# A change to a kernel

A Trainium2 kernel in raw Bass. Each change is traced through the code before it is run; then its result is given, and at the end why.

## The inputs

From the reference program:

~~~python
D_MODEL = 1024
BATCH = 1
SEQ = 256
DEPTH = 2
N_MIXERS = 2
N_RET_LAYERS = (DEPTH + 1) // 2
N_CONV_LAYERS = DEPTH // 2
RET_HEADS = D_MODEL // 256
RET_QK_DIM = D_MODEL // RET_HEADS
RET_V_DIM = 2 * D_MODEL // RET_HEADS
RET_CHUNK = 128
ROPE_BASE = 10000.0
CONV_WIDTH = 31
FF_DIM = 7 * D_MODEL // 2
N_EXPERTS = 8
TOP_K = 2
EPS = 1e-6
kernel_name = "hybrid_retention_conformer_moe"
_drawn_inputs = setup_inputs
def setup_inputs(seed: int = 0) -> dict:
    key = jax.random.key(seed)
    ks = jax.random.split(key, 20)
    f32 = jnp.float32
    D, F, E = D_MODEL, FF_DIM, N_EXPERTS
    ret_in = 2 * RET_HEADS * RET_QK_DIM + 2 * RET_HEADS * RET_V_DIM
    ret_v = RET_HEADS * RET_V_DIM
    def nrm(k, shape, fan_in):
        return jax.random.normal(k, shape, f32) * (fan_in ** -0.5)
    def gain(k, shape):
        return 1.0 + 0.02 * jax.random.normal(k, shape, f32)
    def bias(k, shape):
        return 0.02 * jax.random.normal(k, shape, f32)
    return {
        "x": jax.random.normal(ks[0], (BATCH, SEQ, D), f32),
        "positions": jnp.broadcast_to(jnp.arange(SEQ, dtype=jnp.int32)[None, :], (BATCH, SEQ)),
        "norm_mix_g": gain(ks[1], (DEPTH, D)),
        "norm_ffn_g": gain(ks[2], (DEPTH, D)),
        "final_norm_g": gain(ks[3], (D,)),
        "ret_w_in": nrm(ks[4], (N_RET_LAYERS, D, ret_in), D),
        "ret_w_out": nrm(ks[5], (N_RET_LAYERS, ret_v, D), ret_v),
        "conv_w_pw1": nrm(ks[6], (N_CONV_LAYERS, D, 2 * D), D),
        "conv_b_pw1": bias(ks[7], (N_CONV_LAYERS, 2 * D)),
        "conv_w_dw": nrm(ks[8], (N_CONV_LAYERS, CONV_WIDTH, D), CONV_WIDTH),
        "conv_b_dw": bias(ks[9], (N_CONV_LAYERS, D)),
        "conv_ln_g": gain(ks[10], (N_CONV_LAYERS, D)),
        "conv_ln_b": bias(ks[11], (N_CONV_LAYERS, D)),
        "conv_w_pw2": nrm(ks[12], (N_CONV_LAYERS, D, D), D),
        "conv_b_pw2": bias(ks[13], (N_CONV_LAYERS, D)),
        "ffn_w_gu": nrm(ks[14], (N_RET_LAYERS, D, 2 * F), D),
        "ffn_w_down": nrm(ks[15], (N_RET_LAYERS, F, D), F),
        "moe_w_router": nrm(ks[16], (N_CONV_LAYERS, D, E), D),
        "moe_w_gu": nrm(ks[17], (N_CONV_LAYERS, E, D, 2 * F), D),
        "moe_w_down": nrm(ks[18], (N_CONV_LAYERS, E, F, D), F),
    }
def setup_inputs(seed=0):
    import zlib
    import numpy as np
    out = dict(_drawn_inputs(seed))
    spreads = {}
    factors = {'final_norm_g': 9.07,
     'conv_b_pw1': 3.942,
     'conv_ln_g': 2.844,
     'conv_ln_b': 6.661,
     'conv_b_pw2': 4.827}
    for name, (base, spread) in spreads.items():
        noise = np.random.default_rng([zlib.crc32(name.encode()), seed]).standard_normal(out[name].shape)
        drawn = base * np.exp(spread * noise) if base else spread * noise
        out[name] = __import__('jax').numpy.asarray(drawn.astype(out[name].dtype))
    for name, factor in factors.items():
        out[name] = (out[name] * factor).astype(out[name].dtype)
    return out
~~~

## The kernel

This version passes the check below. Parts that the changes do not touch are left out, as marked.

~~~python
import numpy as np
import concourse.bass as bass
from concourse import mybir
from contextlib import ExitStack
SEQ, D, P = 256, 1024, 128
TILES = SEQ // P
HEADS, DQK, DV = 4, 256, 512
FF, NE = 3584, 8
TAPS = 31
EPS = 1e-6
BANK = 512
DC = D // P
RAW, SPLIT = 6, 3
# ... lines 14 to 20 left out
B_MOE = B_PW2 + 4
# ... lines 22 to 26 left out
HALF = P // 2
# ... lines 28 to 37 left out
def trunk(nc, x, positions, norm_mix_g, norm_ffn_g, final_norm_g, ret_w_in, ret_w_out, conv_w_pw1,
# ... lines 39 to 41 left out
    ALU, ACT, AX = mybir.AluOpType, mybir.ActivationFunctionType, mybir.AxisListType
    ctx = ExitStack()
    with ctx:
        ctx.enter_context(nc.allow_non_contiguous_dma(reason="small vectors"))
        cursor = [(nc.sbuf_base + 63) // 64 * 64]
        def at(name, shape, dt, where=None):
            size = int(np.prod(shape[1:])) * 4
            off = cursor[0] if where is None else where
            if where is None:
                cursor[0] += (size + 63) // 64 * 64
            assert off + size <= nc.sbuf_usable_end, (name, off + size)
            return nc.alloc_sbuf_tensor_at(name, shape, dt, offset=off)
# ... lines 54 to 56 left out
        res = at("res", [P, TILES, D], f32)
# ... lines 58 to 65 left out
        ident, earlier, ones, iota, fold, share = (mats[:, i, :] for i in range(6))
# ... lines 67 to 73 left out
        rstd = at("rstd", [P, 2], f32)
# ... lines 75 to 126 left out
        hT32 = at("hT32", [P, DC, SEQ], f32, conv_at + 16384)
        m_at = conv_at + 24576
        yh = at("yh", [P, 2, D], f32r, m_at)
        yl = at("yl", [P, 2, D], f32r, m_at + 8192)
        spare = [at("spare0", [P, BLK], f32, m_at), at("spare1", [P, BLK], f32, conv_at + 8192),
                 at("spare2", [P, BLK], f32, m_at + 8192), at("spare3", [P, BLK], f32, conv_at + 16384)]
        ring = raw + spare
        onehot = at("onehot", [P, TILES, 2 * P], f32r, m_at + 16384)
        onehotT = at("onehotT", [P, 2, SEQ], f32r, m_at + 18432)
        identr = at("identr", [P, P], f32r, m_at + 20480)
        wr = at("wr", [P, DC, NE], f32, m_at + 20992)
        route = at("route", [P, NE * NE + 2 * NE], f32, m_at + 26048)
        perm = at("perm", [P, NE, NE], f32, m_at + 20992)
# ... lines 140 to 146 stand in the diff
        comb = at("comb", [P, TILES, NE + 1], f32, m_at + 23232)
        plan = at("plan", [P, 3, NE + 1], i32, m_at + 23360)
        planf = at("planf", [P, 6, NE], f32, m_at + 23488)
        slot = at("slot", [P, NE, 2 * TILES, 2], f32, m_at + 23680)
        zeros = at("zeros", [P, BANK], f32r, m_at + 24000)
        z_rows = nc.dram_tensor("z_rows", (SEQ + 1, D), f32, kind="Internal").ap()
        table = nc.dram_tensor("slot_table", (2 * NE * P, 1), f32, kind="Internal").ap()
        by_slot = table.rearrange("(p n) o -> p (n o)", p=P)
        xg = at("xg", [P, 4, D], f32, conv_at)
        fill = at("fill", [P, 2 * NE], f32, m_at + 21248)
# ... lines 157 to 163 stand in the diff
        address = at("address", [P, 2, TILES], i32, m_at + 21952)
        doubled = at("doubled", [P, NE, 2], f32, m_at + 22016)
        low = at("low", [P, NE, 2], f32, m_at + 22080)
        folded = at("folded", [P, NE, 2], f32, m_at + 22144)
# ... lines 168 to 171 left out
        acc = at("acc", [P, D], f32, m_at + 12288)
# ... lines 173 to 176 left out
        X = [xx[:, :, 0, :], xx[:, :, 1, :], xb0, xb1]
        bank = [ctx.enter_context(nc.psum_tensor(f"bank{i}", [P, BANK], f32)) for i in range(8)]
        def sem(name):
            return ctx.enter_context(nc.semaphore(name))
# ... lines 181 to 186 left out
        L = {n: sem(f"ld_{n}") for n in ("x0", "x1", "pos", "gain0", "gain1", "gain2", "gain3", "gain4", "mats", "ident",
# ... lines 188 to 190 left out
        rstd_done = sem("rstd_done")
# ... lines 192 to 195 left out
        zT_done = sem("zT_done")
# ... lines 197 to 215 left out
        res_done = sem("res_done")
# ... lines 217 to 247 left out
        hT32_done = sem("hT32_done")
        hT32b_done = sem("hT32b_done")
        lg_ps = sem("lg_ps")
        lg_max = sem("lg_max")
        ex_done = sem("ex_done")
        sel_done = sem("sel_done")
        rank_ps = sem("rank_ps")
        plan_done = sem("plan_done")
        moe_set = sem("moe_set")
# ... lines 257 to 260 left out
        onehot_done = sem("onehot_done")
# ... lines 262 to 275 left out
        rows2_in = sem("rows2_in")
        side_rows_in = sem("side_rows_in")
        gate1_out = sem("gate1_out")
# ... lines 279 to 286 stand in the diff
        order_done = sem("order_done")
        sorted_done = sem("sorted_done")
        side_onehot_done = sem("side_onehot_done")
# ... lines 290 to 307 left out
        dve_seq = sem("dve_seq")
# ... lines 309 to 313 left out
        DOWN = [[bank[4], bank[5]], [bank[6], bank[7]]]
# ... lines 315 to 321 left out
        SCAT_LAST = [bank[0], bank[2], bank[4], bank[5]]
# ... lines 323 to 334 left out
        def landings(block, six=0):
# ... lines 336 to 339 left out
            count = block // RAW + 1 + split_in_two
# ... lines 341 to 366 left out
        def _(sp):
            for t in range(TILES):
                sp.dma_start(res[:, t, :], x[0, t * P:(t + 1) * P, :]).then_inc(L[f"x{t}"], 16)
            def load(base, src, six=0):
# ... lines 371 to 373 left out
                if before >= 0:
                    sp.wait_ge(lo_done, before + 1 + 6 * six)
                elif place == RAW:
                    sp.wait_ge(lnb_ps, 1)
# ... lines 378 to 384 stand in the diff
                return w[half * 512:(half + 1) * 512, bass.ds(col, BANK)].rearrange("(c p) n -> p c n", p=P)
            def rows(w, row):
                return w[bass.ds(row, 256), :].rearrange("(c p) n -> p c n", p=P)
            for n in range(12):
                for half in range(2):
                    load(2 * n + half, cols(ret_w_in[0], half, n * BANK))
                if n == 0:
                    sp.dma_start(posi[:, :], positions[0].rearrange("(t p) -> p t", p=P)).then_inc(L["pos"], 16)
                    sp.dma_start(freq[:, :], c_freq.partition_broadcast(P)).then_inc(L["freq"], 16)
                    for i, w in enumerate((conv_b_dw, conv_ln_g, conv_ln_b)):
                        sp.dma_start(small[i * DC:(i + 1) * DC, :], w[0].rearrange("(c p) -> c p", p=P)).then_inc(L["small"], 16)
                    sp.dma_start(small[3 * DC:5 * DC, :], conv_b_pw1[0].rearrange("(c p) -> c p", p=P)).then_inc(L["small"], 16)
                    sp.dma_start(small[5 * DC:6 * DC, :], norm_ffn_g[1].rearrange("(c p) -> c p", p=P)).then_inc(L["small"], 16)
# ... lines 398 to 414 left out
            for b in range(8):
                q, half = b // 2, b % 2
                sp.wait_ge(lo_done, B_PW1 + b - RAW + 1)
# ... lines 418 to 443 left out
            sp.wait_ge(order_done, 1)
# ... lines 445 to 478 left out
            for t in range(TILES):
                for h in range(2):
                    sp.wait_ge(z_done, 16 + 2 * t + h + 1)
                    cols = slice(h * BANK, (h + 1) * BANK)
                    sp.dma_start(out[0, t * P:(t + 1) * P, cols], z[:, t, cols]).then_inc(out_done, 16)
            sp.wait_ge(out_done, 64)
        @block.gpsimd
        def _(pool):
# ... lines 487 to 490 left out
            def root(k):
                for t in range(TILES):
                    pool.wait_ge(ms_done, 2 * k + t + 1)
                    nc.gpsimd.tensor_tensor(rstd[:, t:t + 1], ms[:, t:t + 1], mhalf[:, 0:1], ALU.pow).then_inc(rstd_done, 1)
# ... lines 495 to 502 left out
            pool.wait_ge(z_done, 12)
            for g in range(GROUPS):
                nc.gpsimd.memset(phases[g][:, 0:PAD // 2], 0.0).then_inc(pad_set, 1)
# ... lines 506 to 512 stand in the diff
            nc.gpsimd.memset(tot[:, 2:3], 0.0).then_inc(scat_ps, 2)
            nc.gpsimd.memset(plan[:, 0:2, 0:1], 0).then_inc(moe_set, 1)
            pool.wait_ge(var_sb, 1)
            nc.gpsimd.tensor_tensor(lnv[:, 1, :], lnv[:, 0, :], mhalf[:, 0:2], ALU.pow).then_inc(lnr_done, 1)
            root(3)
            def build_onehot(dst, place):
                for h in range(2):
                    for n in range(2 * TILES):
                        at_ = n % 2 * P + h * HALF
                        last = nc.gpsimd.tensor_scalar(dst[:, n // 2, at_:at_ + HALF], iota[:, h * HALF:(h + 1) * HALF],
                                                       slot[:, place, n, h:h + 1], None, ALU.is_equal)
                return last
            seq = [0]
            def own(ins):
                seq[0] += 1
                ins.then_inc(pool_seq, 1)
                pool.wait_ge(pool_seq, seq[0])
# ... lines 530 to 535 left out
            for k in range(2):
                for t in range(TILES):
                    nc.gpsimd.indirect_dma_start(out=table, out_offset=bass.IndirectOffsetOnAxis(ap=address[:, k, t:t + 1], axis=0),
                                                 in_=token[:, t:t + 1], in_offset=None).then_inc(table_done, 16)
# ... lines 540 to 557 left out
            def later_plan():
# ... lines 559 to 565 left out
                nc.gpsimd.tensor_copy(plan[:, 0, 2:NE + 1], planf[:, 0, 1:NE]).then_inc(order_done, 1)
# ... lines 567 to 571 left out
            for h in range(2):
                nc.gpsimd.dma_start(flat[1][h * HALF:(h + 1) * HALF, :], by_slot[0:HALF, :]).then_inc(table_read, 16)
# ... lines 574 to 583 left out
            for place in range(1, SIDE):
# ... lines 585 to 594 left out
                build_onehot(onehot, place).then_inc(onehot_done, 1)
# ... lines 596 to 602 left out
        def _(act):
            seq = [0]
            def own(ins):
                seq[0] += 1
                ins.then_inc(act_seq, 1)
                act.wait_ge(act_seq, seq[0])
            act.dma_start(mats[:, 0, :], c_mats[:, 0, :]).then_inc(L["ident"], 16)
            act.dma_start(gains[0:1, 0, :], norm_mix_g[0:1, :]).then_inc(L["gain0"], 16)
            act.dma_start(mats[:, 1:6, :], c_mats[:, 1:6, :]).then_inc(L["mats"], 16)
            def squares(k, tiles=range(TILES)):
                for t in tiles:
                    if k == 0:
# ... lines 615 to 621 stand in the diff
                base, six = absolute(base, six)
                place = home(base, six)
                act.wait_ge(landed_in[place], 16 * landings(base, six) + 16 * six)
                if base >= SPLIT:
                    act.wait_ge(whi_read, base - SPLIT + 1 + 6 * six)
                    act.wait_ge(lo_done, base - SPLIT + 1 + 6 * six)
                nc.scalar.activation(whi[base % SPLIT][:, :], ring[place][:, :], ACT.Copy).then_inc(hi_done, 1)
            def xh_evac(k, tiles=range(TILES)):
                for t in tiles:
                    for q in range(2):
                        act.wait_ge(zT_done, 4 * k + 2 * t + q + 1)
                        nc.scalar.activation(xh[:, 4 * q:4 * q + 4, t, :],
                                             bank[2 * t + q][:, :].rearrange("p (c n) -> p c n", c=4),
                                             ACT.Copy).then_inc(xh_done, 1)
# ... lines 636 to 650 left out
            for n in range(1, 12):
                hi(2 * n)
                hi(2 * n + 1)
                if n == 1:
                    act.wait_ge(small_ps, 1)
                    nc.scalar.activation(smallT[:, :], bank[4][:, 256:304], ACT.Copy).then_inc(small_sb, 1)
                    nc.scalar.activation(wdwT[:, :], bank[4][:, 0:248], ACT.Copy).then_inc(small_sb, 1)
# ... lines 658 to 665 left out
            for h in range(HEADS):
                act.wait_ge(qkT_done, 2 * h + 1)
                nc.scalar.activation(qT[:, 2 * h:2 * h + 2, :], bank[QKT[2 * h]][:, :].rearrange("p (c n) -> p c n", c=2),
                                     ACT.Copy).then_inc(qTc, 1)
# ... lines 670 to 675 left out
            def oTh_evac(h):
                for t in range(TILES):
                    act.wait_ge(oT_ps, 2 * h + t + 1)
                    nc.scalar.activation(oTh[:, 4 * h:4 * h + 4, t * P:(t + 1) * P],
                                         bank[6 + t][:, :].rearrange("p (c n) -> p c n", c=4), ACT.Copy).then_inc(oTh_done, 1)
# ... lines 681 to 702 left out
            def silu(s, before, tiles, scaled=False):
# ... lines 704 to 706 left out
                for t in range(tiles):
                    if scaled:
                        act.wait_ge(rstd_done, 4)
# ... lines 710 to 758 left out
            act.dma_start(wr[:, :, :], moe_w_router[0].rearrange("(c p) e -> p c e", p=P)).then_inc(L["wr"], 16)
            act.dma_start(route[:, :], c_route.partition_broadcast(P)).then_inc(L["route"], 16)
# ... lines 761 to 825 left out
            for t in range(TILES):
                act.wait_ge(lnr_done, 1)
                nc.scalar.activation(diag[:, t, :], ident, ACT.Copy, scale=lnv[:, 1, t:t + 1]).then_inc(lnd_done, 1)
            for c in range(DC):
                act.wait_ge(yn_done, c + 1)
                own(nc.scalar.activation(y[:, c, :], y[:, c, :], ACT.Silu, bias=smallT[:, 2 * DC + c:2 * DC + c + 1],
                                         scale=smallT[:, DC + c:DC + c + 1]))
                nc.scalar.activation(xh[:, c, :, :], y[:, c, :].rearrange("p (t n) -> p t n", t=TILES), ACT.Copy).then_inc(vh_done, 1)
# ... lines 834 to 854 stand in the diff
            nc.scalar.activation(warm[:, 0:1], smallT[:, 0:1], ACT.Silu)
            act.wait_ge(zn_done, 2)
            for t in range(TILES):
                act.dma_start(z_rows[t * P:(t + 1) * P, :], z[:, t, :]).then_inc(z_stored, 16)
            def xh_gathered(e, banks=bank):
                for q in range(2):
                    act.wait_ge(gather_ps, 2 * e + q + 1)
                    nc.scalar.activation(xh[:, 4 * q:4 * q + 4, 0, :], banks[q][:, :].rearrange("p (c n) -> p c n", c=4),
                                         ACT.Copy).then_inc(xeh_done, 1)
# ... lines 864 to 869 left out
            def ohT_evac(e, tiles):
                act.wait_ge(ohT_ps, e + 1)
                nc.scalar.activation(onehotT[:, 0:tiles, :],
                                     bank[6][:, 0:tiles * SEQ].rearrange("p (s n) -> p s n", s=tiles),
                                     ACT.Copy).then_inc(ohT_done, 1)
            def y_hi(used):
                act.wait_ge(pe_done, used)
                for n in range(2):
                    nc.scalar.activation(yh[:, 0, n * BANK:(n + 1) * BANK], DOWN[0][n][:, :], ACT.Copy).then_inc(yh_done, 1)
# ... lines 879 to 909 left out
            def gate_out(s, before):
# ... lines 911 to 913 left out
                nc.scalar.activation(gate_in, bank[0][:, :], ACT.Copy).then_inc(silu_done, 1)
            def up_out(before):
                act.wait_ge(pe_done, before)
                nc.scalar.activation(up_in, bank[2][:, :], ACT.Copy).then_inc(hid_done, 1)
# ... lines 918 to 921 left out
            def hidT_hi(s):
                act.wait_ge(hid_done, 2 * s)
                nc.scalar.activation(hT[:, :, 0, HALF:P], hidT, ACT.Copy).then_inc(hTh_done, 1)
# ... lines 925 to 950 left out
            def side_gates_out(before):
                act.wait_ge(pe_done, before)
                nc.scalar.activation(side_hid[:, 1, :], SIDE_BANKS[1][:, :], ACT.Copy).then_inc(gate1_out, 1)
# ... lines 954 to 963 left out
            def hidden_hi(s, kind):
                if kind == FEW:
                    act.wait_ge(hid_done, hids(s))
                    nc.scalar.activation(hT[:, :, 0, HALF:P], hidT, ACT.Copy).then_inc(hTh_done, 1)
                else:
                    hTh_evac(s, 1)
            def gates(s, before, kind):
                act.wait_ge(pe_done, before)
                act.wait_ge(hid_done, hids(s))
                if kind == FEW:
                    act.wait_ge(hT_ps, 2 * s)
                    nc.scalar.activation(gate_in, bank[0][:, :], ACT.Copy).then_inc(silu_done, 1)
                else:
                    nc.scalar.activation(sgate[:, 0, :], bank[0][:, :], ACT.Silu).then_inc(silu_done, 3)
            def ups(s, before, kind):
                if kind == FEW:
                    up_out(before)
                    act.wait_ge(hT_ps, 2 * s + 1)
                    nc.scalar.activation(gate_sum, halves_of(bank[0])[0], ACT.Copy).then_inc(silu_done, 1)
# ... lines 983 to 988 left out
            def turned(s, kind):
                if kind == FEW:
# ... lines 991 to 993 left out
                    nc.scalar.activation(up_sum, halves_of(bank[2])[0], ACT.Copy).then_inc(hid_done, 1)
# ... lines 995 to 1035 left out
            def side_y_hi():
                act.wait_ge(side_done, 1)
                act.wait_ge(tile1_free, 2 * MAINS)
                for n in range(2):
                    nc.scalar.activation(yh[:, 0, n * BANK:(n + 1) * BANK], SIDE_DOWN[0][n][:, :], ACT.Copy).then_inc(yh_done, 1)
                nc.scalar.activation(yh[:, 1, :], acc[:, :], ACT.Copy).then_inc(side_yh_done, 1)
# ... lines 1042 to 1047 left out
                with act.Fori(1, 3) as j:
                    plain_step(s + 4 + j, kind, six + j)
                hidden_hi(s + STEPS, kind)
            def main_onehotT_out(i):
# ... lines 1052 to 1057 stand in the diff
                if part == 0:
                    few_front(e)
                for i in steps_of(part):
                    few_step(e, i)
# ... lines 1062 to 1121 left out
            nc.scalar.activation(onehotT[:, 0, :], bank[5][:, 0:SEQ], ACT.Copy).then_inc(ohT_done, 1)
            act.wait_ge(side_ohT_ps, 1)
            nc.scalar.activation(side_onehotT[:, :, :], bank[4][:, :].rearrange("p (s n) -> p s n", s=2),
                                 ACT.Copy).then_inc(side_ohT_done, 1)
            act.wait_ge(side_gather_ps, 1)
            for q in range(4):
                for t, xb in enumerate((xb0, xb1)):
                    nc.scalar.activation(xb[:, 2 * q:2 * q + 2, 0:P], SIDE_ROWS[q][:, :, t, :],
                                         ACT.Copy).then_inc(side_xh_done, 1)
# ... lines 1131 to 1154 left out
            for n in range(2):
                nc.scalar.activation(last_yh[:, n * BANK:(n + 1) * BANK], DOWN[0][n][:, :], ACT.Copy).then_inc(yh_done, 1)
            squares(4)
        @block.vector
        def _(dve):
            seq = [0]
            def own(ins):
                seq[0] += 1
                ins.then_inc(dve_seq, 1)
                dve.wait_ge(dve_seq, seq[0])
            def lo(base, six=0):
# ... lines 1166 to 1169 left out
                nc.vector.tensor_tensor(wlo[base % SPLIT][:, :], ring[home(base, six)][:, :],
                                        whi[base % SPLIT][:, :].bitcast(f32), ALU.subtract).then_inc(lo_done, 1)
# ... lines 1172 to 1174 left out
            def normalise(k, t, halves=(0, 1)):
                dve.wait_ge(L[f"gain{k}"], 16)
                dve.wait_ge(rstd_done, 2 * k + t + 1)
                for h in halves:
                    cols = slice(h * BANK, (h + 1) * BANK)
# ... lines 1180 to 1195 left out
            def normalise_first(t):
                dve.wait_ge(gain_ps, 1)
                dve.wait_ge(rstd_done, t + 1)
                for h in range(2):
                    cols = slice(h * BANK, (h + 1) * BANK)
# ... lines 1201 to 1268 left out
            def head(h):
# ... lines 1270 to 1278 left out
                for t in range(TILES):
                    m = 2 * h + t
                    nc.vector.scalar_tensor_tensor(o[:, h, t, :], bank[OB[h] + t][:, :], mv[:, m, 0:1], sg[:, h, t, :],
                                                   ALU.subtract, ALU.mult).then_inc(o_free, 1)
            def oTl_evac(h):
                for t in range(TILES):
                    dve.wait_ge(oTh_done, 2 * h + t + 1)
                    nc.vector.tensor_tensor(oTl[:, 4 * h:4 * h + 4, t * P:(t + 1) * P],
                                            bank[6 + t][:, :].rearrange("p (c n) -> p c n", c=4),
                                            oTh[:, 4 * h:4 * h + 4, t * P:(t + 1) * P].bitcast(f32),
                                            ALU.subtract).then_inc(oTl_done, 1)
# ... lines 1290 to 1308 left out
            def residual(n, used, banks=DOWN):
                for t in range(TILES):
# ... lines 1311 to 1314 left out
                    for h in range(2):
                        cols = slice(h * BANK, (h + 1) * BANK)
                        last = nc.vector.tensor_tensor(res[:, t, cols], banks[t][h][:, :], res[:, t, cols], ALU.add)
                    last.then_inc(res_done, 1)
# ... lines 1319 to 1323 left out
            def add_banks(t, banks):
                for h in range(2):
                    cols = slice(h * BANK, (h + 1) * BANK)
                    last = nc.vector.tensor_tensor(res[:, t, cols], banks[t][h][:, :], res[:, t, cols], ALU.add)
# ... lines 1328 to 1334 stand in the diff
            lo(B_FFN)
            dve.wait_ge(half_down, 1)
            add_banks(0, DOWN_R)
            times_gain(1, 0)
            dve.wait_ge(pe_done, B_FFN)
            add_banks(1, DOWN_R)
            times_gain(1, 1)
# ... lines 1342 to 1371 left out
            def vl(c):
                dve.wait_ge(vh_done, c + 1)
                nc.vector.tensor_tensor(xl[:, c, :, :], y[:, c, :].rearrange("p (t n) -> p t n", t=TILES),
                                        xh[:, c, :, :].bitcast(f32), ALU.subtract).then_inc(vl_done, 1)
# ... lines 1376 to 1433 left out
            count = [0]
# ... lines 1435 to 1481 left out
            dve.wait_ge(L["wr"], 16)
# ... lines 1483 to 1485 left out
            for c in range(DC):
                nc.vector.tensor_tensor(y[:, c, :], y[:, c, :], bank[0][:, 0:SEQ], ALU.subtract).then_inc(yc_done, 1)
# ... lines 1488 to 1501 left out
            dve.wait_ge(L["bias2"], 16)
            for t in range(TILES):
                last = nc.vector.tensor_tensor(res[:, t, :], res[:, t, :], bias2[:, :], ALU.add)
# ... lines 1505 to 1578 stand in the diff
                for q in range(2):
                    dve.wait_ge(xeh_done, 2 * e + q + 1)
# ... lines 1581 to 1586 stand in the diff
            more = w64[:, 0, 0, :].rearrange("p (a b) -> p a b", a=NE)
            tied = w64[:, 0, 1, :].rearrange("p (a b) -> p a b", a=NE)
            nc.vector.tensor_tensor(more, of_f, of_e, ALU.is_gt)
            own(nc.vector.tensor_tensor(tied, of_f, of_e, ALU.is_equal))
            own(nc.vector.tensor_tensor(tied, tied, before, ALU.mult))
            own(nc.vector.tensor_tensor(more, more, tied, ALU.add))
            own(nc.vector.reduce_sum(planf[:, 5, :], more, AX.X))
            own(nc.vector.tensor_tensor(perm[:, :, :], planf[:, 5, :].unsqueeze(1).to_broadcast([P, NE, NE]),
                                        route[:, 72:72 + NE].unsqueeze(2).to_broadcast([P, NE, NE]), ALU.is_equal))
# ... lines 1596 to 1618 left out
            def y_lo(e):
                for n in range(2):
                    dve.wait_ge(yh_done, 2 * e + n + 1)
                    cols = slice(n * BANK, (n + 1) * BANK)
                    nc.vector.tensor_tensor(yl[:, 0, cols], DOWN[0][n][:, :], yh[:, 0, cols].bitcast(f32),
                                            ALU.subtract).then_inc(yl_done, 1)
            def y_lo2(n2):
                dve.wait_ge(y2h_done, n2 + 1)
                for n in range(2):
                    cols = slice(n * BANK, (n + 1) * BANK)
                    last = nc.vector.tensor_tensor(yl[:, 1, cols], DOWN[1][n][:, :], yh[:, 1, cols].bitcast(f32), ALU.subtract)
                last.then_inc(y2l_done, 1)
            def accumulate(e, banks=SCAT, share_at=None, halves=(0, 1)):
                for n in halves:
                    dve.wait_ge(scat_ps, 2 * e + n + 1)
                    for t in range(TILES):
                        cols = slice(n * BANK, (n + 1) * BANK)
# ... lines 1636 to 1639 left out
                        if n == 1:
                            last.then_inc(res_done, 1)
# ... lines 1642 to 1671 left out
            def hidT_lo(s):
                dve.wait_ge(hTh_done, s)
                nc.vector.tensor_tensor(hT[:, :, 0, P:P + HALF], hidT, hT[:, :, 0, HALF:P].bitcast(f32),
                                        ALU.subtract).then_inc(hTl_done, 1)
# ... lines 1676 to 1742 left out
            def side_sum(n):
                dve.wait_ge(acc_set, 1)
                dve.wait_ge(tile1_done, n)
                for h in range(2):
                    cols = slice(h * BANK, (h + 1) * BANK)
# ... lines 1748 to 1794 left out
            def side_y_lo():
                for n in range(2):
                    dve.wait_ge(yh_done, 2 * SIDE + n + 1)
                    cols = slice(n * BANK, (n + 1) * BANK)
                    nc.vector.tensor_tensor(yl[:, 0, cols], SIDE_DOWN[0][n][:, :], yh[:, 0, cols].bitcast(f32),
                                            ALU.subtract).then_inc(yl_done, 1)
                dve.wait_ge(side_yh_done, 1)
                nc.vector.tensor_tensor(yl[:, 1, :], acc[:, :], yh[:, 1, :].bitcast(f32), ALU.subtract).then_inc(side_yl_done, 1)
# ... lines 1803 to 1809 left out
                plain_step(s + 5, kind, six + 1)
                plain_step(s + 6, kind, six + 2, True)
            def row_addresses():
# ... lines 1813 to 1820 stand in the diff
                own(nc.vector.scalar_tensor_tensor(mark[:, :, :], ranks, 2.0 * NE, mark[:, :, :], ALU.mult, ALU.add))
                nc.vector.reduce_max(cell[:, 0, :], mark[:, :, :], AX.X)
                own(nc.vector.reduce_sum(both[:, :], mark[:, :, :], AX.X))
                own(nc.vector.tensor_tensor(cell[:, 1, :], both[:, :], cell[:, 0, :], ALU.subtract))
                own(nc.vector.tensor_scalar(second[:, :, :], cell[:, :, :], 2.0 * NE * (P + 1) + 0.5, 1.0 - 2.0 * NE * P,
                                            ALU.is_gt, ALU.mult))
                for t in range(TILES):
                    nc.vector.tensor_scalar(token[:, t:t + 1], token[:, 2:3], -1.0, P * (t + 1) - 1.0, ALU.mult, ALU.add)
# ... lines 1829 to 1931 left out
            for n in range(2):
                dve.wait_ge(yh_done, 2 * NE + n + 1)
                cols = slice(n * BANK, (n + 1) * BANK)
                nc.vector.tensor_tensor(last_yl[:, cols], DOWN[0][n][:, :], last_yh[:, cols].bitcast(f32),
                                        ALU.subtract).then_inc(yl_done, 1)
            accumulate(SIDE, SCAT_SIDE, NE, (1,))
            dve.wait_ge(res_done, 2 * SIDE + 8)
            for t in range(TILES):
                dve.wait_ge(scat_ps, 2 * NE + t + 1)
                for n in range(2):
                    cols = slice(n * BANK, (n + 1) * BANK)
# ... lines 1943 to 1947 left out
        def _(pe):
# ... lines 1949 to 2230 left out
            pe.wait_ge(res_done, 2)
# ... lines 2232 to 2312 left out
            for r in range(4):
# ... lines 2314 to 2326 left out
                for t in range(TILES):
                    for c in range(2):
                        for n in range(2):
                            last = nc.tensor.matmul(DOWN[t][n][:, :], xh[:, 2 * r + c, t, :],
                                                    wlo[base % SPLIT][:, c * D + n * BANK:c * D + (n + 1) * BANK],
                                                    start=False, stop=r == 3 and c == 1)
                    if r == 3 and t == 0:
# ... lines 2334 to 2368 stand in the diff
                    for t in range(TILES):
                        last = nc.tensor.matmul(dst, z[:, t, c * P:(c + 1) * P],
                                                onehot[:, t, tile * P:(tile + 1) * P].bitcast(f32),
# ... lines 2372 to 2382 left out
            def side_gather():
                pe.wait_ge(side_rows_in, 32)
                for c in range(DC):
                    for t in range(TILES):
                        at_ = c % 2 * SEQ + t * P
# ... lines 2388 to 2395 left out
            def scatter(e, tiles, banks=SCAT, back=onehotT, halves=(0, 1)):
                for n in halves:
                    cols = slice(n * BANK, (n + 1) * BANK)
# ... lines 2399 to 2429 left out
            def expert(e, need):
                six, done = STEPS * e, STEPS * e + STEPS
                pe.wait_ge(onehot_done, e + 1)
# ... lines 2433 to 2448 left out
                pe.wait_ge(res_done, 2 * e + 8)
# ... lines 2450 to 2478 left out
                expert_rows(B_MOE + 41, 2, True, need, six)
            pe.wait_ge(zn_done, TILES)
            pe.wait_ge(onehot0_done, 1)
# ... lines 2482 to 2488 stand in the diff
                expert(e, need)
            def plain_turn(dst, src):
                for c in range(4):
                    last = nc.tensor.transpose(dst[:, c * P:(c + 1) * P], src[:, c * P:(c + 1) * P], ident)
# ... lines 2493 to 2548 left out
            def side_fold(need, n):
                pe.wait_ge(gate1_out, n)
                with pe.If(need > 2):
                    nc.tensor.matmul(SIDE_BANKS[1][:, :], ident, side_hid[:, 1, :], start=True, stop=True).then_inc(gate1_ps, 1)
# ... lines 2553 to 2666 left out
            for t in range(TILES):
                for n in range(2):
                    dst, cols = SCAT_LAST[2 * t + n][:, :], slice(n * BANK, (n + 1) * BANK)
# ... lines 2670 to 2673 left out
def constants():
# ... lines 2675 to 2685 left out
    lg = np.log1p(-(2.0 ** (-5.0 - np.arange(HEADS, dtype=np.float64))))
# ... lines 2687 to 2695 left out
    route = np.concatenate([(e[None, :] < e[:, None]).reshape(-1), first, rank_at]).astype(f)
# ... lines 2697 to 2713 left out
~~~

## The check

Each version is built for the chip and then run in the instruction-level simulator with its race detector on. The run must end, and the outputs must be finite and agree with the reference within bounds. A version can fail by a data race, a semaphore race, a deadlock, NaN or inf, wrong values, a read of memory that it has not written, or a refusal by the build. The simulator fills memory that was never written with NaN and refuses most reads of bytes that still belong to an earlier tile.

## Change 1, to the kernel above

~~~diff
--- before.py
+++ after.py
@@ -140,7 +140,6 @@
         sorted4 = at("sorted4", [P, 4, NE], f32, m_at + 21504)
         lg = at("lg", [P, TILES, NE], f32, m_at + 21504)
         srt = at("srt", [P, TILES, 8], f32, m_at + 21568)
-        lgT = at("lgT", [NE, SEQ], f32, m_at + 21632)
         w64 = at("w64", [P, 2, TILES, 64], f32, m_at + 21632)
         rk = at("rk", [P, 8, TILES, NE], f32, m_at + 22656)
         tot = at("tot", [P, 4], f32, m_at + 23168)
@@ -157,7 +156,7 @@
         token = at("token", [P, 3], f32, m_at + 21312)
         row_of = at("row_of", [P, NE, 2], i32, m_at + 21376)
         mark = at("mark", [P, TILES, NE], f32, m_at + 21632)
-        twice = at("twice", [P, NE], f32, m_at + 21696)
+        twice = at("twice", [P, NE], f32, m_at + 21328)
         both = at("both", [P, TILES], f32, m_at + 21760)
         cell = at("cell", [P, 2, TILES], f32, m_at + 21824)
         second = at("second", [P, 2, TILES], f32, m_at + 21888)
@@ -279,8 +278,8 @@
         gate1_ps = sem("gate1_ps")
         onehot0_done = sem("onehot0_done")
         wr_done = sem("wr_done")
-        lgT_ps = sem("lgT_ps")
-        lgT_done = sem("lgT_done")
+        res_half = sem("res_half")
+        lg_sb = sem("lg_sb")
         tile1_done = sem("tile1_done")
         acc_set = sem("acc_set")
         side_done = sem("side_done")
@@ -378,7 +377,7 @@
                 elif place == RAW + 2:
                     sp.wait_ge(lo_done, B_MOE + 1)
                 elif place == RAW + 3:
-                    sp.wait_ge(lgT_ps, TILES)
+                    sp.wait_ge(lg_ps, TILES)
                 dst = ring[place][:, :].rearrange("p (c n) -> p c n", c=src.shape[1])
                 sp.dma_start(dst, src).then_inc(landed_in[place], 16)
             def cols(w, half, col):
@@ -506,7 +505,6 @@
             nc.gpsimd.memset(zeros[:, :].bitcast(f32), 0.0).then_inc(moe_set, 1)
             nc.gpsimd.memset(onehotT[:, :, :].bitcast(f32), 0.0).then_inc(moe_set, 1)
             nc.gpsimd.memset(comb[:, :, 0:1], 0.0).then_inc(moe_set, 1)
-            nc.gpsimd.memset(rk[:, 5, 0, :], 0.0).then_inc(moe_set, 1)
             nc.gpsimd.memset(fill[:, :], float(SEQ)).then_inc(fill_set, 1)
             nc.gpsimd.memset(tot[:, 0:1], 0.0).then_inc(yh_done, 2)
             nc.gpsimd.memset(tot[:, 1:2], 0.0).then_inc(yl_done, 2)
@@ -615,7 +613,10 @@
                         act.wait_ge(L[f"x{t}"], 16)
                         act.wait_ge(mhalf_set, 2)
                     else:
-                        act.wait_ge(res_done, 2 * (k - 1 if k < 4 else k - 1 + NE) + t + 1)
+                        if k == 3:
+                            act.wait_ge(res_half, 2 * t + 2)
+                        else:
+                            act.wait_ge(res_done, 2 * (k - 1 if k < 4 else k - 1 + NE) + t + 1)
                     dst = unread[:, t, :] if k == 1 else unread3[:, t, :] if k == 3 else z[:, t, :]
                     nc.scalar.activation(dst, res[:, t, :], ACT.Square, accum_out=ss[:, t:t + 1]).then_inc(ss_done, 1)
             def hi(base, six=0):
@@ -834,21 +835,18 @@
             hi(B_PW2 + 3)
             hi(B_MOE)
             hi(B_MOE + 1)
-            for t in range(TILES):
-                if t == 0:
-                    squares(3, (0,))
-                act.wait_ge(zT_done, 12 + 2 * t + 1)
-                nc.scalar.activation(hT32[:, 0:4, t * P:(t + 1) * P],
-                                     bank[2 * t][:, :].rearrange("p (c n) -> p c n", c=4), ACT.Copy).then_inc(hT32_done, 1)
-            squares(3, (1,))
-            for t in range(TILES):
-                act.wait_ge(lgT_ps, t + 1)
-                nc.scalar.activation(lgT[:, t * P:(t + 1) * P], bank[4 + t][0:NE, 0:P], ACT.Copy).then_inc(lgT_done, 1)
+            def hT32_evac(t, q):
+                act.wait_ge(zT_done, 12 + 2 * t + q + 1)
+                nc.scalar.activation(hT32[:, 4 * q:4 * q + 4, t * P:(t + 1) * P],
+                                     bank[2 * t + q][:, :].rearrange("p (c n) -> p c n", c=4), ACT.Copy).then_inc(hT32_done, 1)
+            hT32_evac(0, 0)
+            hT32_evac(0, 1)
+            hT32_evac(1, 1)
+            squares(3)
             for t in range(TILES):
                 act.wait_ge(z_done, 12 + 2 * t + 2)
                 act.wait_ge(rstd_done, 6 + t + 1)
                 nc.scalar.activation(z[:, t, :], z[:, t, :], ACT.Copy, scale=rstd[:, t:t + 1]).then_inc(zn_done, 1)
-            hi(B_MOE + 2)
             nc.scalar.activation(identr[:, :], ident, ACT.Copy).then_inc(identr_done, 1)
             act.wait_ge(lg_max, 1)
             nc.scalar.activation(rk[:, 0, :, :], rk[:, 7, :, :], ACT.Exp).then_inc(ex_done, 1)
@@ -1052,6 +1050,7 @@
                 act.wait_ge(ohT_ps, i + SOLO + 1)
                 nc.scalar.activation(onehotT[:, 0, :], bank[3][:, 0:SEQ], ACT.Copy).then_inc(ohT_done, 1)
             xh_gathered(0)
+            hi(B_MOE + 2)
             act.wait_ge(plan_done, 1)
             hi(B_MOE + 3)
             def part_few(e, part):
@@ -1328,7 +1327,10 @@
                 last.then_inc(res_done, 1)
             def times_gain(k, t):
                 dve.wait_ge(L[f"gain{k}"], 16)
-                dve.wait_ge(res_done, 2 * k - 1 + t)
+                if k == 3:
+                    dve.wait_ge(res_half, 2 * t + 2)
+                else:
+                    dve.wait_ge(res_done, 2 * k - 1 + t)
                 for h in range(2):
                     cols = slice(h * BANK, (h + 1) * BANK)
                     nc.vector.tensor_tensor(z[:, t, cols], res[:, t, cols], gains[:, k % 2, cols], ALU.mult).then_inc(z_done, 1)
@@ -1505,74 +1507,74 @@
             own(last)
             lo(B_MOE)
             lo(B_MOE + 1)
+            def add_halves(t):
+                for h in range(2):
+                    cols = slice(h * BANK, (h + 1) * BANK)
+                    last = nc.vector.tensor_tensor(res[:, t, cols], DOWN[t][h][:, :], res[:, t, cols], ALU.add)
+                    last.then_inc(res_half, 1)
             dve.wait_ge(half_down, 3)
-            add_banks(0, DOWN)
+            add_halves(0)
             dve.wait_ge(pe_done, B_MOE)
-            add_banks(1, DOWN)
+            add_halves(1)
+            dve.wait_ge(zT_done, 15)
+            nc.vector.tensor_copy(hT32[:, 0:4, P:SEQ],
+                                  bank[2][:, :].rearrange("p (c n) -> p c n", c=4)).then_inc(hT32b_done, 1)
+            times_gain(3, 0)
             mean_square(3, 0)
-            for t in range(TILES):
-                dve.wait_ge(zT_done, 12 + 2 * t + 2)
-                nc.vector.tensor_copy(hT32[:, 4:8, t * P:(t + 1) * P],
-                                      bank[2 * t + 1][:, :].rearrange("p (c n) -> p c n", c=4)).then_inc(hT32b_done, 1)
-            times_gain(3, 0)
+            times_gain(3, 1)
             mean_square(3, 1)
-            times_gain(3, 1)
+            nc.vector.tensor_scalar(twice[:, :], iota[:, 0:NE], 2.0, 1.0, ALU.mult, ALU.add)
+            nc.vector.reduce_sum(token[:, 2:3], earlier, AX.X)
             dve.wait_ge(L["route"], 16)
-            dve.wait_ge(lg_ps, 1)
-            for t in range(TILES):
-                dve.wait_ge(rstd_done, 6 + t + 1)
-                last = nc.vector.tensor_scalar(lg[:, t, :], bank[6][:, t * NE:(t + 1) * NE], rstd[:, t:t + 1], None, ALU.mult)
-            own(last)
+            dve.wait_ge(lg_ps, TILES)
+            own(nc.vector.tensor_copy(lg[:, :, :], bank[6][:, 0:TILES * NE].rearrange("p (t e) -> p t e", t=TILES)))
             before = route[:, 0:64].rearrange("p (a b) -> p a b", a=NE)
-            for t in range(TILES):
-                le = lg[:, t, :].unsqueeze(2).to_broadcast([P, NE, NE])
-                lf = lg[:, t, :].unsqueeze(1).to_broadcast([P, NE, NE])
-                nc.vector.tensor_tensor(w64[:, 0, t, :].rearrange("p (a b) -> p a b", a=NE), lf, le, ALU.is_gt)
-                last = nc.vector.tensor_tensor(w64[:, 1, t, :].rearrange("p (a b) -> p a b", a=NE), lf, le, ALU.is_equal)
-            own(last)
-            own(nc.vector.tensor_tensor(w64[:, 1, :, :], w64[:, 1, :, :],
+            pairs = [w64[:, i, :, :].rearrange("p t (a b) -> p t a b", a=NE) for i in range(2)]
+            own(nc.vector.tensor_tensor(pairs[0], lg[:, :, :].unsqueeze(2).to_broadcast([P, TILES, NE, NE]),
+                                        lg[:, :, :].unsqueeze(3).to_broadcast([P, TILES, NE, NE]), ALU.is_ge))
+            own(nc.vector.tensor_tensor(w64[:, 1, :, :], w64[:, 0, :, :],
                                         route[:, 0:64].unsqueeze(1).to_broadcast([P, TILES, 64]), ALU.mult))
-            own(nc.vector.tensor_tensor(w64[:, 0, :, :], w64[:, 0, :, :], w64[:, 1, :, :], ALU.add))
-            own(nc.vector.reduce_sum(rk[:, 1, :, :], w64[:, 0, :, :].rearrange("p t (a b) -> p t a b", a=NE), AX.X))
-            own(nc.vector.tensor_scalar(rk[:, 4, :, :], rk[:, 1, :, :], 1.5, None, ALU.is_lt))
-            nc.vector.tensor_copy(rk[:, 6, 0, :], rk[:, 4, 0, :])
-            nc.vector.tensor_tensor(rk[:, 6, 1, :], rk[:, 4, 0, :], rk[:, 4, 1, :], ALU.add).then_inc(sel_done, 1)
+            own(nc.vector.tensor_tensor(pairs[0], pairs[1], pairs[1].rearrange("p t a b -> p t b a"), ALU.subtract))
+            own(nc.vector.reduce_sum(rk[:, 1, :, :], pairs[0], AX.X))
+            nc.vector.scalar_tensor_tensor(rk[:, 4, :, :], rk[:, 1, :, :], NE - 2.5,
+                                           iota[:, 0:NE].unsqueeze(1).to_broadcast([P, TILES, NE]),
+                                           ALU.add, ALU.is_lt).then_inc(sel_done, 1)
             for t in range(TILES):
                 own(nc.vector.max(srt[:, t, :], lg[:, t, :]))
-                last = nc.vector.tensor_scalar(rk[:, 7, t, :], lg[:, t, :], srt[:, t, 0:1], None, ALU.subtract)
+                dve.wait_ge(rstd_done, 6 + t + 1)
+                last = nc.vector.tensor_scalar(rk[:, 7, t, :], lg[:, t, :], srt[:, t, 0:1], rstd[:, t:t + 1],
+                                               ALU.subtract, ALU.mult)
             last.then_inc(lg_max, 1)
             dve.wait_ge(rank_ps, 1)
+            dve.wait_ge(sel_done, 1)
             pref = bank[5][:, 0:TILES * NE].rearrange("p (t e) -> p t e", t=TILES)
             own(nc.vector.scalar_tensor_tensor(rk[:, 5, :, :], pref, 1.0, rk[:, 4, :, :], ALU.add, ALU.mult))
+            def first_rows(tile, h, places, base):
+                for t in range(TILES):
+                    at_ = tile * P + h * HALF
+                    last = nc.vector.tensor_scalar(onehot[:, t, at_:at_ + HALF], iota[:, base:base + HALF],
+                                                   places[:, t:t + 1], None, ALU.is_equal)
+                return last
+            first_place = rk[:, 5, :, 0]
+            folded_place = slot[:, 0, 0:2 * TILES:2, 1]
+            dve.wait_ge(rank_ps, 2)
+            nc.vector.tensor_scalar(planf[:, 3, 0:1], bank[4][:, 0:1], HALF + 0.5, -float(HALF), ALU.is_gt,
+                                    ALU.mult).then_inc(dve_seq, 1)
+            seq[0] += 1
+            first_rows(0, 0, first_place, 1)
+            dve.wait_ge(dve_seq, seq[0])
+            own(nc.vector.tensor_scalar(folded_place, first_place, planf[:, 3, 0:1], None, ALU.add))
+            first_rows(0, 1, folded_place, 1).then_inc(onehot0_done, 1)
+            dve.wait_ge(moe_set, 4)
             for i in range(3):
-                last = nc.vector.tensor_scalar(planf[:, i, :], bank[5][:, 2 * NE:3 * NE], (i + 1) * HALF + 0.5, None, ALU.is_gt)
+                last = nc.vector.tensor_scalar(planf[:, i, 0:1], bank[4][:, 0:1], (i + 1) * HALF + 0.5, None,
+                                               ALU.is_gt)
             own(last)
-            nc.vector.tensor_scalar(planf[:, 3, :], planf[:, 0, :], -float(HALF), HALF - 1.0, ALU.mult,
-                                    ALU.add).then_inc(res_done, 2)
-            last = nc.vector.tensor_tensor(planf[:, 4, :], planf[:, 1, :], planf[:, 2, :], ALU.subtract)
-            own(last)
-            own(nc.vector.tensor_scalar(planf[:, 4, :], planf[:, 4, :], float(HALF), -1.0 - P, ALU.mult, ALU.add))
-            dve.wait_ge(moe_set, 5)
-            for t in range(TILES):
-                place = rk[:, 5, t, :]
-                nc.vector.tensor_scalar(slot[:, 0:NE, 2 * t, 0], place, -1.0, None, ALU.add)
-                nc.vector.tensor_tensor(slot[:, 0:NE, 2 * t, 1], place, planf[:, 3, :], ALU.add)
-                nc.vector.tensor_scalar(slot[:, 0:NE, 2 * t + 1, 0], place, -1.0 - P, None, ALU.add)
-                last = nc.vector.tensor_tensor(slot[:, 0:NE, 2 * t + 1, 1], place, planf[:, 4, :], ALU.add)
-            own(last)
-            def first_onehot(tile):
-                for h in range(2):
-                    for t in range(TILES):
-                        at_ = tile * P + h * HALF
-                        last = nc.vector.tensor_scalar(onehot[:, t, at_:at_ + HALF], iota[:, h * HALF:(h + 1) * HALF],
-                                                       slot[:, 0, 2 * t + tile, h:h + 1], None, ALU.is_equal)
-                return last
-            first_onehot(0).then_inc(onehot0_done, 1)
-            first_onehot(1).then_inc(onehot_done, 1)
-            count = bank[5][:, 2 * NE:3 * NE]
+            count = bank[4][:, 0:NE]
             nc.vector.tensor_copy(rk[:, 6, 0, :], count)
-            nc.vector.tensor_copy(rk[:, 6, 1, :], iota[:, 0:NE])
-            own(nc.vector.tensor_tensor(planf[:, 5, :], count, route[:, 64:64 + NE], ALU.add))
+            nc.vector.tensor_copy(rk[:, 6, 1, :], iota[:, 0:NE]).then_inc(res_done, 4)
+            own(nc.vector.tensor_tensor(planf[:, 4, 0:1], planf[:, 1, 0:1], planf[:, 2, 0:1], ALU.subtract))
+            nc.vector.tensor_tensor(planf[:, 5, :], count, route[:, 64:64 + NE], ALU.add)
             own(nc.vector.tensor_tensor(planf[:, 0, 0:1], planf[:, 0, 0:1], planf[:, 1, 0:1], ALU.add))
             nc.vector.tensor_tensor(plan[:, 0, 1:2], planf[:, 0, 0:1], planf[:, 2, 0:1], ALU.add).then_inc(plan_done, 1)
             def xl_gathered(e, banks=bank):
@@ -1581,6 +1583,12 @@
                     nc.vector.tensor_tensor(xl[:, 4 * q:4 * q + 4, 0, :], banks[q][:, :].rearrange("p (c n) -> p c n", c=4),
                                                    xh[:, 4 * q:4 * q + 4, 0, :].bitcast(f32), ALU.subtract).then_inc(xel_done, 1)
             xl_gathered(0)
+            second_place = slot[:, 0, 1:2 * TILES:2, :]
+            own(nc.vector.tensor_scalar(planf[:, 4, 0:1], planf[:, 4, 0:1], float(HALF), -1.0 - P, ALU.mult, ALU.add))
+            nc.vector.tensor_scalar(second_place[:, :, 0], first_place, -1.0 - P, None, ALU.add)
+            own(nc.vector.tensor_scalar(second_place[:, :, 1], first_place, planf[:, 4, 0:1], None, ALU.add))
+            first_rows(1, 0, second_place[:, :, 0], 0)
+            first_rows(1, 1, second_place[:, :, 1], HALF).then_inc(onehot_done, 1)
             lo(B_MOE + 2)
             of_e = planf[:, 5, :].unsqueeze(2).to_broadcast([P, NE, NE])
             of_f = planf[:, 5, :].unsqueeze(1).to_broadcast([P, NE, NE])
@@ -1813,8 +1821,6 @@
                 ranks = sorted4[:, 0:TILES, :]
                 nc.vector.tensor_scalar(doubled[:, :, 0], sorted4[:, 2, :], HALF + 0.5, None, ALU.is_lt)
                 nc.vector.tensor_scalar(doubled[:, :, 1], sorted4[:, 2, :], P + HALF + 0.5, None, ALU.is_lt)
-                nc.vector.tensor_scalar(twice[:, :], iota[:, 0:NE], 2.0, 1.0, ALU.mult, ALU.add)
-                nc.vector.reduce_sum(token[:, 2:3], earlier, AX.X)
                 own(nc.vector.tensor_scalar(mark[:, :, :], ranks, 0.5, None, ALU.is_gt))
                 own(nc.vector.tensor_tensor(mark[:, :, :], mark[:, :, :],
                                             twice[:, :].unsqueeze(1).to_broadcast([P, TILES, NE]), ALU.mult))
@@ -2334,35 +2340,39 @@
                         last.then_inc(half_down, 1)
                 last.then_inc(pe_done, 1)
             for t in range(TILES):
-                pe.wait_ge(res_done, 5 + t)
                 for c in range(DC):
+                    if c % 4 == 0:
+                        pe.wait_ge(res_half, 2 * t + c // 4 + 1)
                     last = nc.tensor.transpose(bank[2 * t + c // 4][:, c % 4 * P:(c % 4 + 1) * P],
                                                res[:, t, c * P:(c + 1) * P], ident)
                     if c % 4 == 3:
                         last.then_inc(zT_done, 1)
             pe.wait_ge(wr_done, 1)
             for t in range(TILES):
-                pe.wait_ge(hT32_done, t + 1)
-                pe.wait_ge(hT32b_done, t + 1)
                 for c in range(DC):
-                    last = nc.tensor.matmul(bank[4 + t][0:NE, 0:P], wr[:, c, :], hT32[:, c, t * P:(t + 1) * P],
+                    if c % 4 == 0:
+                        if t == 0:
+                            pe.wait_ge(hT32_done, c // 4 + 1)
+                        elif c == 0:
+                            pe.wait_ge(hT32b_done, 1)
+                        else:
+                            pe.wait_ge(hT32_done, 3)
+                    last = nc.tensor.matmul(bank[6][:, t * NE:(t + 1) * NE], hT32[:, c, t * P:(t + 1) * P], wr[:, c, :],
                                             start=c == 0, stop=c == DC - 1)
-                last.then_inc(lgT_ps, 1)
-            for t in range(TILES):
-                pe.wait_ge(lgT_done, t + 1)
-                last = nc.tensor.transpose(bank[6][:, t * NE:(t + 1) * NE], lgT[:, t * P:(t + 1) * P], ident[0:NE, 0:NE])
-            last.then_inc(lg_ps, 1)
+                last.then_inc(lg_ps, 1)
             def keep_busy(products):
                 for _ in range(products):
                     nc.tensor.matmul(bank[7][:, :], zeros[:, 0:P], zeros[:, :], start=True, stop=True)
-            pe.wait_ge(moe_set, 5)
+            pe.wait_ge(moe_set, 4)
             keep_busy(6)
             pe.wait_ge(sel_done, 1)
-            nc.tensor.matmul(bank[5][:, 0:3 * NE], earlier,
-                             rk[:, 4:6, :, :].rearrange("p i t e -> p (i t e)")[:, 0:3 * NE], start=True, stop=False)
-            nc.tensor.matmul(bank[5][:, NE:3 * NE], ones, rk[:, 6, :, :].rearrange("p t e -> p (t e)"),
-                             start=False, stop=True).then_inc(rank_ps, 1)
-            keep_busy(4)
+            nc.tensor.matmul(bank[5][:, 0:2 * NE], earlier, rk[:, 4, :, :].rearrange("p t e -> p (t e)"),
+                             start=True, stop=False)
+            nc.tensor.matmul(bank[5][:, NE:2 * NE], ones, rk[:, 4, 0, :], start=False, stop=True).then_inc(rank_ps, 1)
+            for t in range(TILES):
+                last = nc.tensor.matmul(bank[4][:, 0:NE], ones, rk[:, 4, t, :], start=t == 0, stop=t == TILES - 1)
+            last.then_inc(rank_ps, 1)
+            keep_busy(3)
             def gather(tile, halfway=None):
                 for c in range(DC):
                     dst = bank[2 * tile + c // 4][:, c % 4 * P:(c % 4 + 1) * P]
@@ -2482,7 +2492,7 @@
             gather(0, gather_ps).then_inc(gather_ps, 1)
             pe.wait_ge(identr_done, 1)
             pe.wait_ge(plan_done, 1)
-            pe.wait_ge(moe_set, 5)
+            pe.wait_ge(moe_set, 4)
             with pe.Fori(0, SOLO) as e:
                 need = need_of(pe, e)
                 opening_gates(e, need)
~~~

### Trace

**Step 1. The hunks in order.**
- Buffers: `lgT` goes. `twice` moves to m_at+21328.
- Semaphores: `lgT_ps` and `lgT_done` go. `res_half` and `lg_sb` arrive.
- SP: place RAW+3 waits on `lg_ps` 2.
- Pool: the memset of `rk[:, 5, 0, :]` goes.
- ACT: `squares(3)` waits on `res_half`. It now makes three hT32 copies. `hi(B_MOE + 2)` moves behind `xh_gathered(0)`.
- DVE: per-half adds, one hT32 copy (bank 2), new rank arithmetic, rows of expert 0 only, `res_done` +4. `twice` and `token[:, 2:3]` are computed earlier.
- PE: transposes per half, logits straight into bank 6, ranks in bank 5, counts in bank 4, `moe_set` 4.

**Step 2. Placement.** `fill` covers 21248 to 21312, `token` 21312 to 21324, `twice` 21328 to 21360, and `row_of` starts at 21376. `perm` and `wr` end at 21248. The early values therefore survive until `row_addresses`, and `mark` (21632 to 21696) does not touch them. Many `own` calls lie between the unowned writes and their readers.

**Step 3. Counts of `moe_set`.** The printed memsets are zeros, onehotT, comb and plan, one each, which gives 4. The removed one was the fifth. Both printed PE waits and the DVE wait say 4.

**Step 4. `res_half` and the transposes.** DVE increments it once per half: t=0 gives 1 and 2, t=1 gives 3 and 4. PE waits on `2 * t + c // 4 + 1`: c=0..3 of t=0 read columns 0 to 511 after 1, c=4 waits for 2, and t=1 waits for 3 and 4. ACT and `times_gain` wait on `2 * t + 2`, both halves. Could the logits in bank 6 overrun `DOWN[1][0]`, the same bank? PE has passed `res_half` 3 and 4 before any logit matmul, so the reads of banks 6 and 7 are over.

**Step 5. hT32.** ACT copies (0,0) after `zT_done` 13, (0,1) after 14 and (1,1) after 16, giving `hT32_done` 1, 2, 3. DVE copies bank 2 after 15. PE asks for `hT32_done` 1, `hT32_done` 2, `hT32b_done` 1 and `hT32_done` 3, in the order c=0, c=4 of t=0, then c=0, c=4 of t=1. Each matches the four-chunk group it reads. No cycle arises: the PE transposes depend only on DVE's adds, which precede DVE's wait for 15. ACT reaches `squares(3)` after 16, and DVE's `mean_square(3, 0)` comes after its copy. All four banks 0 to 3 are drained before `gather`. Spare3 shares hT32's bytes, and its load waits on `lg_ps` 2, after the last matmul that reads them.

**Step 6. Logits.** `hT32` as stationary operand [128 x 128] with `wr[:, c, :]` gives tokens on partitions and 8 columns. Does the start at t=1 damage t=0? The Trainium skill's PSUM page says the first matmul clears bits over the bank, not data. The t=0 group is already finished, so its columns stay.

**Step 7. Rank arithmetic.** pairs[0][a,b] = lg_b >= lg_a, and `route` keeps b<a. Subtracting the transpose and summing over b yields: for b<a, [lg_b >= lg_a]; for b>a, [lg_b > lg_a] - 1. The sum is rank - (7 - a). The test sum + 5.5 < a is rank < 1.5, with ties going to the lower index. That equals the old rule. The operands have three free dimensions, which fits the skill's description of three 3-D patterns for this layout (partitions come apart from them). Each in-place reuse sits behind an `own`.

**Step 8. Unscaled logits.** rstd is positive, so the order is kept. `rk[:, 7]` is (lg - max) * rstd with two fp32 pointer scalars, behind `rstd_done` 7 and 8. Pool's `root(3)` depends on `mean_square`, which DVE has already issued.

**Step 9. Rank and count products.** Bank 5 columns 0 to 15 take `earlier`, and columns 8 to 15 accumulate `ones` times tile 0, where bits are already set. The inclusive tile offset is as before. Bank 4 sums both tiles to the counts. Columns 0 to 7 of bank 5 closed with stop=False, but the second product of that bank carries the stop, and `rank_ps` 1 follows it. DVE reads bank 4 only after `rank_ps` 2. Banks 4 and 5 were last read by `add_halves(0)`, before `sel_done`.

**Step 10. Expert 0 rows.** Tile 0, half 0: iota 1..64 against the one-based place. Half 1: place - 64 if count > 64, otherwise place itself; the old version gave the same duplicate. Unselected tokens hold 0 or -64 and never match. Tile 1: place - 129 against 0..63. The other half, with planf[4], is -65 for counts 129 to 192 (values 64..127), -129 otherwise. `0:4:2` and `1:4:2` select slots 0, 2 and 1, 3. iota reaches index 127, inside 128.

The onehot writes now precede DVE's `moe_set` wait. Do they overtake Pool's clearing stage? `rank_ps` 2 comes from PE after `pe.wait_ge(moe_set, 4)`, so the order is carried across. The write of `plan` still follows DVE's own `moe_set` wait.

**Step 11. Unwritten columns.** planf[:, 0:5, 1:8] and slot for experts 1 to 7 are no longer filled here. Would a later reader find NaN? The old values stood in natural expert order, while later work uses sorted order through `sorted4` (ranks, count, index from rk 5 and 6, all still written). The writes of the sorted slots are left out; nothing printed reads the dropped values.

**Step 12. `res_done`.** It stood at 4. Previously +1, +1, +2 made 8; now +4 makes 8, and `2 * e + 8` at e=0 matches. The read of bank 4 for planf[5] comes after that increment. Could PE overwrite bank 4? PE waits on `plan_done`, which DVE issues after that read and an `own`. `gather(0)` uses banks 0 and 1 only.

**Step 13. Late tile-1 rows.** DVE builds them after `xl_gathered(0)`, which needs ACT's copy and PE's `gather(0)`; neither needs `onehot_done`. `hi(B_MOE + 2)` needs `whi_read` of B_PW2+3 and an older lo, both past. Block order stays +2, +3, so `hi_done` counts hold. Tile-1 columns 128 to 255 are apart from those `gather(0)` reads.

**Step 14. Weighing.** The riskiest new access is the logit write into bank 6, which held the down product; `pe.wait_ge(res_half, 2 * t + c // 4 + 1)` closes it. The next is the early onehot write, closed through `rank_ps` 2. The residual risk is unseen readers of `rk[:, 1]`, of `slot`, or of `moe_set` at 5. The printed lines show no fault, so a pass is expected.

Verdict before the run: it passes the check (chance of passing: 83 in 100).

### Result

The version was refused by the build.

~~~text
AssertionError: SBUF tensor twice_148 offset=224208 not aligned to 32
  line 2721, in kernel: trunk(nc, *args)
  line 159, in trunk: twice = at("twice", [P, NE], f32, m_at + 21328)
  line 53, in at: return nc.alloc_sbuf_tensor_at(name, shape, dt, offset=off)
~~~

## Trying a fix

The build refuses the placement of `twice`: byte 224208 leaves 16 when divided by 32. The change set `twice` to `m_at + 21328`, so `m_at` is 202880, a multiple of 32, and 21328 is 16 past one. The old 21696 was a multiple. A repair has to keep the 32 bytes of `twice` clear of early and late neighbours, because it is now written before the rank work: the old place lies inside `w64`. Here `token` ends at 21324 and `row_of` starts at 21376. The only multiple of 32 between them that leaves 32 bytes is 21344, and it ends exactly at `row_of`. The printed neighbours `fill` 21248, `token` 21312, `row_of` 21376 and `mark` 21632 are all multiples, and the change moves no other buffer.

~~~diff
--- before.py
+++ after.py
@@ -157,5 +157,5 @@
         row_of = at("row_of", [P, NE, 2], i32, m_at + 21376)
         mark = at("mark", [P, TILES, NE], f32, m_at + 21632)
-        twice = at("twice", [P, NE], f32, m_at + 21328)
+        twice = at("twice", [P, NE], f32, m_at + 21344)
         both = at("both", [P, TILES], f32, m_at + 21760)
         cell = at("cell", [P, 2, TILES], f32, m_at + 21824)
~~~

Byte 224224 is 7007 times 32, so the refusal goes. The range 21344 to 21376 meets neither `token` nor `row_of`, and no count changes. Bytes 21360 to 21376 are new against the change, and a left-out buffer could lie there. The larger risk is a fault that the refusal hid, in the early one-hot rows, the `res_half` waits or the narrowed `planf` and `slot` writes; the printed lines show none, so a pass is likely. Chance of passing: 80 in 100.

The patched version passed the check.

The pass confirms that byte 224224 is accepted and that no fault hidden behind the refusal shows in the simulator; it settles nothing about the chip. The patch cures the fault: `twice` starts on an allowed offset, and the early computation of `twice` stays as the change wanted it. No order is added. Left-out buffers at 21360 to 21376 stay unseen in the printed lines, but the race detector reported no conflict.

## Why change 1 failed

The rule comes from the message: this builder's `nc.alloc_sbuf_tensor_at` wants a multiple of 32. The Trainium skill's SBUF page asks only that an operand start at a multiple of its element size, and 224208 is a multiple of 4, so the allocator is stricter. In `at()` a given `where` passes through unrounded. Before the change 21696 = 32 x 678 kept the line legal.

On a chip. The build refuses this version, so no program exists and nothing reaches a chip.

The trace in hindsight. Step 2 went wrong. It placed `twice` at "21328 to 21360" and tested only overlap with its neighbours. That result is right, but the start was never divided by anything. Step 14 then looked for the risk only in accesses and unseen readers, so its expected pass was wrong.

The printed code gave a strong hint. The explicit offsets beside it, 21248, 21312, 21376, 21632, 21696, 21760, 21824, 21888 and 21952, are all multiples of 32, even where `token` needs only 12 bytes and has 64 to the next buffer, and the cursor starts and grows in multiples of 64. The new 21328 is the odd one among them, chosen tightly behind `token`. The exact rule is not printed before the message, but the odd constant was.

The patched version, which differs from the failing one only in that offset, passed, so the simulator run agrees with the trace's other findings of no fault.

To carry over. When a change gives a hand-placed SBUF tensor a new offset, check the start for divisibility by 32 as well as the byte range for overlap, because this builder refuses offsets off that grid.
